# A change to a kernel

A Trainium2 kernel in raw Bass. Each change is traced through the code before it is run; then its result is given, and at the end why.

## The inputs

From the reference program:

~~~python
D_MODEL = 1024
BATCH = 1
SEQ = 256
DEPTH = 2
CHUNK = 64
EPS = 1e-6
LRU_WIDTH = D_MODEL
LRU_BLOCKS = 16
LRU_BLOCK_DIM = LRU_WIDTH // LRU_BLOCKS
LRU_CONV = 4
LRU_C = 8.0
RET_QK_DIM = 256
RET_V_DIM = 512
RET_HEADS = D_MODEL // RET_QK_DIM
RET_QK = RET_HEADS * RET_QK_DIM
RET_V = RET_HEADS * RET_V_DIM
ROPE_BASE = 10000.0
SC_WIDTH = D_MODEL
SC_CONV = 3
D_FF = 2816
SPLIT_SIZES = (LRU_WIDTH, LRU_WIDTH, RET_QK, RET_QK, RET_V, RET_V,
               SC_WIDTH, SC_WIDTH, SC_WIDTH, 3 * D_MODEL)
MIX_IN = sum(SPLIT_SIZES)
DEPTH_2 = 1
HEAD_DIM = 64
N_HEADS_A = 8
N_KV_A = 2
GROUP_A = N_HEADS_A // N_KV_A
WINDOW_A = 128
N_HEADS_B = 8
DILATED_PATTERNS = ((128, 1), (512, 4), (2048, 16))
WIDTH_A = N_HEADS_A * HEAD_DIM
WIDTH_B = N_HEADS_B * HEAD_DIM
D_MIX = WIDTH_A + WIDTH_B
KV_WIDTH_A = N_KV_A * HEAD_DIM
D_IN_PROJ = WIDTH_A + 2 * KV_WIDTH_A + 3 * WIDTH_B
N_BIAS_HEADS = N_HEADS_A + N_HEADS_B
NUM_BUCKETS = 32
MAX_DISTANCE = 1024
D_FF_2 = 4 * D_MODEL
def setup_inputs(seed=0):
    out = dict(first_inputs(seed))
    for name, value in second_inputs(seed + 1).items():
        if name != "x":
            out[name + "_2"] = value
    return out
def setup_inputs(seed=0):
    import zlib
    import numpy as np
    out = dict(_drawn_inputs(seed))
    spreads = {}
    factors = {'lru_b_a': 8.0,
     'lru_b_x': 8.0,
     'ffn2_pre_g': 3.499,
     'ffn2_post_g': 4.916,
     'g_pre_mix_2': 3.913,
     'sink_a_2': 8.0,
     'g_out_a_2': 33.301,
     'g_out_b_2': 34.359,
     'g_post_mix_2': 17.157,
     'g_pre_mlp_2': 20.73,
     'g_post_mlp_2': 26.655,
     'b_ple_gate_2': 38.738,
     'g_post_ple_2': 36.418}
    for name, (base, spread) in spreads.items():
        noise = np.random.default_rng([zlib.crc32(name.encode()), seed]).standard_normal(out[name].shape)
        drawn = base * np.exp(spread * noise) if base else spread * noise
        out[name] = __import__('jax').numpy.asarray(drawn.astype(out[name].dtype))
    for name, factor in factors.items():
        out[name] = (out[name] * factor).astype(out[name].dtype)
    return out
~~~

## The kernel

This version passes the check below. Parts that the changes do not touch are left out, as marked.

~~~python
from contextlib import ExitStack
import numpy as np
import concourse.bass as bass
from concourse import mybir
F32 = mybir.dt.float32
F32R = mybir.dt.float32r
I32 = mybir.dt.int32
ALU = mybir.AluOpType
ACT = mybir.ActivationFunctionType
AX_X = mybir.AxisListType.X
ds = bass.ds
P = 128
S = 256
D = 1024
# ... lines 15 to 20 left out
TT = S // P
KD = D // P
SLOTC = 256
FFN_PAIRS = D_FF // SLOTC
FIRST_PAIRS = 8
# ... lines 26 to 30 left out
STAGES = [("xa", 4), ("q", 4), ("k", 4), ("ya", 4), ("v0", 4), ("ga", 4), ("v1", 4), ("lru_out", 4), ("g", 8),
# ... lines 32 to 42 left out
MC = {"xa": 0, "ya": 1024, "q": 2048, "k": 3072, "v": 4096, "g": 6144, "sb": 8192, "sc": 9216,
# ... lines 44 to 56 left out
ENDS = {next(s for s, n in enumerate(TILES_BY) if n >= 16 * i + 16): 4 + i for i in range(5)}
# ... lines 58 to 65 left out
G_UP, G_GATE = len(ENTRY) - 2, len(ENTRY) - 1
THREE_ROWS, THREE_HEADS = range(1, G_UP), range(1, G_UP - 1)
HEADSLOT = {}
for _g, _c in enumerate(ENTRY):
    for _i in range(3 if _g in THREE_HEADS else 2):
        HEADSLOT[_c + _i] = (_g, _i)
ASIDE = {_c + 1: _g for _g, _c in enumerate(ENTRY)}
# ... lines 73 to 81 left out
def due(n):
    if n in HEADSLOT or n - 1 in ASIDE or n - 1 in HEADSLOT and HEADSLOT[n - 1][1] == 2:
        return None
    return n + 2 if n + 2 < B_END and n + 2 not in ASIDE and n + 2 not in LENT else None
def split_order():
    order = [0, 1, 2, 3, 4]
    for n in range(2, B_END):
# ... lines 89 to 94 left out
        if n + 1 in ENTRY:
            order += [m for m in (n + 3, n + 4, n + 5) if m < B_END]
            if n + 3 in HEADSLOT:
# ... lines 98 to 100 left out
POS = {n: i for i, n in enumerate(ORDER)}
# ... lines 102 to 110 left out
    def __init__(self, sem, per, primed=0):
        self.sem, self.per, self.primed = sem, per, primed
    def at(self, l, k):
        return l * self.per + (self.primed + k)
class Chain:
    def __init__(self, eng, sem):
        self.eng, self.sem, self.n = eng, sem, 0
# ... lines 118 to 145 left out
def build(nc, t, out, scratch):
    ctx = ExitStack()
    with ctx:
# ... lines 149 to 152 left out
        def signal(name, per, primed=0):
            return Signal(sem(name), per, primed)
# ... lines 155 to 162 left out
        with ExitStack() as shared:
            a0 = shared.enter_context(nc.sbuf_tensor("a0", [P, 8 * (S + 3)], F32))
# ... lines 165 to 168 left out
        act2 = sb("act2", [P, 2, 512])
        mul2 = sb("mul2", [P, 2, 512])
# ... lines 171 to 184 left out
        ps = ctx.enter_context(nc.psum_tensor("ps", [P, 8, 512], F32))
# ... lines 186 to 189 left out
        rows, bias_rows = a1[0:32, D:2 * D], a0[0:32, 0:D]
# ... lines 191 to 220 left out
            return [a.rearrange("p (k n) -> p k n", n=512) for a in parts(n)]
        def half_bank(e, tt):
            return ps[:, (2 + 2 * e) % 4 + tt, :]
        def columns_of(a, e, tt):
            return by_token(a)[:, tt, 512 * e:512 * e + 512]
        def ret_bank(i):
            return ps[:, 4 if i else 7, :]
        def row_view(n):
            return [a.rearrange("p (k n) -> p k n", n=D) for a in parts(n)]
        raw_loaded = [sem(f"raw_loaded{i}") for i in range(RAW)]
        heads_done = sem("heads_done")
        split_done = sem("split_done")
        slot_used = sem("slot_used")
        x_loaded = [sem(f"x_loaded{i}") for i in range(TT)]
        x_ready = signal("x_ready", 4, -4)
        pre_sum = signal("pre_sum", 4)
        pre_scale = signal("pre_scale", 2)
        pre_gained = signal("pre_gained", 4)
        pre_scaled = signal("pre_scaled", 4)
        u_turned = signal("u_turned", 4)
        u_head = signal("u_head", 4)
# ... lines 242 to 248 stand in the diff
        post_scale = signal("post_scale", 2, -2)
        gain_loaded = signal("gain_loaded", 16, -16)
        pre_gain_loaded = signal("pre_gain_loaded", 16, -16)
        first_row_loaded, ones_ready, first_spread = sem("first_row_loaded"), sem("ones_ready"), sem("first_spread")
        act_ready = signal("act_ready", 2 * FFN_PAIRS, 2)
        mul_ready = signal("mul_ready", 2 * FFN_PAIRS, 2)
        h_ready = signal("h_ready", 2 * FFN_PAIRS)
        gate_summed = signal("gate_summed", 2 * FFN_PAIRS)
        gate_low = signal("gate_low", 2 * FFN_PAIRS)
        up_low = signal("up_low", 2 * FFN_PAIRS)
        vec_turned, vec_ready = sem("vec_turned"), sem("vec_ready")
        lru_w_loaded = signal("lru_w_loaded", 4 * 16)
        xa_ready = signal("xa_ready", 4)
        xc_ready = signal("xc_ready", KD)
        lru_gates = signal("lru_gates", KD)
        lru_acts = signal("lru_acts", KD)
        gated_x = signal("gated_x", KD, 2)
        decays_ready = signal("decays_ready", 1)
        roots_ready = signal("roots_ready", 1)
        q_ready = signal("q_ready", 4)
        k_ready = signal("k_ready", 4)
# ... lines 270 to 342 left out
                        k, c = k0 + 4 * (j % per), c0 + 512 * (j // per)
                        src = w[:, k:k + 4, c:c + 512]
                    elif name in MC:
                        src = w_mix_in[:, l * KD:l * KD + KD, MC[name] + SLOTC * j:MC[name] + SLOTC * (j + 1)]
                    else:
                        src = w_out[name][:, l * KD + 2 * j:l * KD + 2 * j + 2, :]
                    SOURCE[n] = src
        for j in range(9):
            SOURCE[B_IN + j] = b_w["w_in"][:, :, SLOTC * IN_COLUMNS[j]:SLOTC * (IN_COLUMNS[j] + 1)]
        for j in range(4):
            SOURCE[B_O + j] = b_w["w_o"][:, 2 * j:2 * j + 2, :]
            SOURCE[B_GATE + j] = b_w["w_ple_gate"][:, 2 * j:2 * j + 2, :]
        for part in range(2):
            up, down = (B_UP, B_DN) if part == 0 else (B_UP2, B_DN2)
            for j in range(8):
                c, k = SLOTC * (8 * part + j), 2 * (8 * part + j)
                SOURCE[up + j] = b_w["w_up"][:, :, c:c + SLOTC]
                SOURCE[down + j + (down + j >= B_PLE)] = b_w["w_down"][:, k:k + 2, :]
        SOURCE[B_PLE] = b_w["w_ple_proj"][:, 0:2, :]
        def size(n):
            return 2048
        def row_bank(g, q):
            return ps[:, q if g == G_UP else 4 + q, :]
        def turned(g, tt, half):
            return ps[:, 4 + 2 * tt + half, :]
        def third_rows(tt):
            return act2[:, 1, S * tt:S * tt + S]
        def plain_gate(l, which, p):
            return p == 0 or p == 1 and 3 * l + 2 * which in THREE_HEADS
        def band(h):
            return (a1 if h % BANDS < 5 else a2)[:, (h % 5) * BIASW:(h % 5 + 1) * BIASW]
        def attended(h, tt):
            return ps[:, 6 + h // 4 % 2, S * tt + 64 * (h % 4):S * tt + 64 * (h % 4) + 64]
        def wide_halves(bank):
            return [ps[:, bank:bank + 2, S * i:S * i + S] for i in range(2)]
        def bcast(row, n):
            return row.broadcast_to([P, n])
        VECTORS = [(slice(v, v + NV * (DEPTH - 1) + 1, NV), slice(0, D), t[name]) for v, name in (
            (V_CB, "lru_conv_b"), (V_BA, "lru_b_a"), (V_BX, "lru_b_x"), (V_LAM, "lru_lambda"))]
        for l in range(DEPTH):
            VECTORS += [(slice(l * NV + V_CW, l * NV + V_CW + 4), slice(0, D), t["lru_conv_w"][l]),
                        (slice(l * NV + V_SW, l * NV + V_SW + 3), slice(0, D), t["sc_conv_w"][l])]
        def load_vectors(queue, vectors, loaded):
            for part, cols, src in vectors:
                queue.dma_start(rows[part, cols], src).then_inc(loaded, 16)
        def of_layer(l):
            return vec[:, :, l * NV:l * NV + NV]
        def halves(q):
            return slice(512 * (q % 2), 512 * (q % 2) + 512)
        block = ctx.enter_context(nc.Block())
        @block.sync
        def _(sp):
            for tt in range(TT):
                sp.dma_start(x[:, tt, :], t["x"].rearrange("b (t p) d -> p (b t) d", p=P)[:, tt, :]).then_inc(x_loaded[tt], 16)
            for i, n in enumerate(ORDER):
# ... lines 398 to 408 left out
        def _(pool):
# ... lines 410 to 450 left out
            for l in range(DEPTH):
# ... lines 452 to 478 left out
                for m, name in enumerate(("lru_w_a", "lru_w_x")):
# ... lines 480 to 511 left out
            for kind in range(2):
                for tt in range(TT):
                    pool.wait_ge(b["attn_sum"], 4 * kind + 3 + tt)
                    i, first = 2 * kind + tt, 4 * kind + tt
                    own.done(nc.gpsimd.tensor_scalar(attn_ms[:, i:i + 1], attn_ss[:, first:first + 1],
                                                     attn_ss[:, first + 2:first + 3], EPS, ALU.add, ALU.add))
# ... lines 518 to 535 left out
        def _(act):
            A = nc.scalar.activation
            own = Chain(act, act_own)
            def head(n, only=None):
# ... lines 540 to 544 left out
                for c in range(2):
                    if only is None or only == c:
                        part = slice(c * size(n) // 2, (c + 1) * size(n) // 2)
                        A(parts(n)[0][:, part], raw[i % RAW][:, part], ACT.Copy).then_inc(heads_done, 1)
# ... lines 549 to 560 left out
                  accum_out=post_ss[:, q:q + 1]).then_inc(post_sum.sem, 1)
            def pre_squares(g, tt):
                for q in (2 * tt, 2 * tt + 1):
                    if g == 0:
                        act.wait_ge(x_loaded[tt], 16)
                    else:
                        act.wait_ge(x_ready.sem, x_ready.at(g, q + 1))
                    A(a5[:, 512 * q:512 * q + 512], x[:, tt, halves(q)], ACT.Square, scale=D ** -0.5,
                      accum_out=pre_ss[:, q:q + 1]).then_inc(pre_sum.sem, 1)
            def u_heads(g, tt):
                for half in range(2):
                    act.wait_ge(u_turned.sem, u_turned.at(g, 2 * tt + half + 1))
                    A(u_hi[:, 4 * half:4 * half + 4, P * tt:P * tt + P],
                      turned(g, tt, half).rearrange("p (k n) -> p k n", n=P), ACT.Copy).then_inc(u_head.sem, 1)
            def head_copy(g, tt):
                if tt == 0:
                    act.wait_ge(head_mm.sem, head_mm.at(g, 1))
                else:
                    act.wait_ge(slot_used, ENTRY[g] + 2)
                A(mul2[:, tt, :], ps[:, 4 + 2 * tt, :], ACT.Copy).then_inc(head_rows.sem, 1 if g in THREE_HEADS else 2)
            def third_copy(g, tt):
                if tt == 0:
                    act.wait_ge(head_mm.sem, head_mm.at(g, 2))
                else:
                    act.wait_ge(slot_used, ENTRY[g] + 3)
                A(third_rows(tt), ps[:, 5 + 2 * tt, 0:S], ACT.Copy).then_inc(head_rows.sem, 1)
            def boundary(g, by):
                post_square(g, 0, by)
                post_square(g, 1, by)
                pre_squares(g, 0)
                post_square(g, 2, by)
                post_square(g, 3, by)
                u_heads(g, 0)
                head(ENTRY[g] + 2)
                pre_squares(g, 1)
                u_heads(g, 1)
                head_copy(g, 0)
                head(ENTRY[g] + 3)
                head(ENTRY[g] + 4)
                head_copy(g, 1)
            def long_boundary(g, by):
                n = ENTRY[g]
                post_square(g, 0, by)
                post_square(g, 1, by)
                pre_squares(g, 0)
                head(n + 2)
                post_square(g, 2, by)
                u_heads(g, 0)
                post_square(g, 3, by)
                pre_squares(g, 1)
                head(n + 3)
                u_heads(g, 1)
                head_copy(g, 0)
                head(n + 4)
                if g in THREE_HEADS:
                    third_copy(g, 0)
                head_copy(g, 1)
                if g in THREE_HEADS:
                    third_copy(g, 1)
# ... lines 620 to 626 stand in the diff
                pair = FFN_PAIRS * which + p
                n = base + (2 * p if p < FIRST_PAIRS else FFN_IN2 + 2 * (p - FIRST_PAIRS))
                emptied(n)
                act.wait_ge(mul_ready.sem, mul_ready.at(l, pair - 1))
                if plain_gate(l, which, p):
                    A(act2[:, pair % 2, :], ps[:, 4 + 2 * p, :], ACT.Silu).then_inc(act_ready.sem, 1)
                else:
                    A(act2[:, pair % 2, :].rearrange("p (a n) -> p a n", a=2), wide_halves(0)[1], ACT.Copy)\
                     .then_inc(gate_low.sem, 1)
            def silu_of_sum(l, which, p):
                pair = FFN_PAIRS * which + p
                act.wait_ge(gate_summed.sem, gate_summed.at(l, pair + 1))
                A(act2[:, pair % 2, :], act2[:, pair % 2, :], ACT.Silu).then_inc(act_ready.sem, 1)
            def up_lows(l, which, base, p):
                pair = FFN_PAIRS * which + p
                emptied(base + (2 * p if p < FIRST_PAIRS else FFN_IN2 + 2 * (p - FIRST_PAIRS)) + 1)
                act.wait_ge(h_ready.sem, h_ready.at(l, pair - 1))
                A(mul2[:, pair % 2, :].rearrange("p (a n) -> p a n", a=2), wide_halves(2)[1], ACT.Copy)\
                 .then_inc(up_low.sem, 1)
            def feed_forward(l, which, base):
                for p in range(FFN_PAIRS):
                    n = base + (2 * p if p < FIRST_PAIRS else FFN_IN2 + 2 * (p - FIRST_PAIRS))
# ... lines 649 to 652 left out
                    if plain_gate(l, which, p):
# ... lines 654 to 663 left out
                    if p == FIRST_PAIRS - 1:
                        for r in range(FIRST_PAIRS):
                            ahead(base + 2 * FIRST_PAIRS + r)
                            early(base + 2 * FIRST_PAIRS + r)
                            if which == 0 and l == 0 and r == 1:
                                act.wait_ge(angles, 1)
                                for r2, wave in enumerate((sin2, cos2)):
# ... lines 671 to 676 left out
            def mix_heads(l, e):
                for tt in range(TT):
                    act.wait_ge(mix_turned.sem, mix_turned.at(l, 2 * e + tt + 1))
                    A(u_hi[:, 4 * e:4 * e + 4, P * tt:P * tt + P], half_bank(e, tt).rearrange("p (k n) -> p k n", n=P),
                      ACT.Copy).then_inc(mix_head.sem, 1)
            def mixer(l):
                lv = of_layer(l)
                for name, count in STAGES:
                    for j in range(count):
# ... lines 686 to 688 left out
                        pair = slice(2 * j, 2 * j + 2)
                        pv = ps[:, bank, :].rearrange("p (a n) -> p a n", a=2)
                        c = m - GATE0
                        if 0 <= c < KD:
# ... lines 693 to 699 left out
                            A(act2[:, 0, S * (c % 2):S * (c % 2) + S], ps[:, 4 + c % 4, S:2 * S], ACT.Sigmoid,
# ... lines 701 to 703 left out
                        if name in ("g", "sc") and (m - 35) % 2 == 0 and 0 <= (m - 35) // 2 < HEADS:
                            h = (m - 35) // 2
                            act.wait_ge(ret_turned.sem, ret_turned.at(l, h + 1))
                            for i in range(2):
                                A(h_hi[:, 4 * h + 2 * i:4 * h + 2 * i + 2, :], ret_bank(i).rearrange("p (k n) -> p k n", n=S),
                                  ACT.Copy).then_inc(ret_head.sem, 1)
                        if (name, j) in (("sc_out", 3), ("mix_out", 1)):
                            mix_heads(l, 0 if name == "sc_out" else 1)
                        if name == "g" and j % 2 == 1:
# ... lines 713 to 716 left out
                            for tt in range(TT):
                                own.done(A(act2[:, 1, :], ps[:, 5 + tt, :], ACT.Square, accum_out=ret_ss[:, tt:tt + 1]))
# ... lines 719 to 721 left out
                        if name in ("xa", "ya", "sc") or name in ("ga", "g", "gb", "gc") and j % 2 == 1:
                            emptied(n)
                        if name == "xa":
                            pv = ps[:, 4 + j if j < 3 else bank, :].rearrange("p (a n) -> p a n", a=2)
                            A(xa_pad[:, pair, 3:3 + S], pv, ACT.Copy).then_inc(xa_ready.sem, 1)
                        elif name == "ya":
                            A(tiles(a2)[:, pair, :], pv, ACT.Gelu_apprx_tanh).then_inc(gelu_ready.sem, 1)
# ... lines 729 to 732 left out
                        elif name in V_HALF and j == 3:
                            emptied(n)
                            act.wait_ge(oa_ready.sem, oa_ready.at(l, 4))
                            A(v_rows[0][:, D * V_HALF[name]:D * V_HALF[name] + D], ps[:, 4:6, :].rearrange("p a n -> p (a n)"),
                              ACT.Copy).then_inc(v_ready0.sem, 1)
# ... lines 738 to 743 left out
                        elif name == "sc":
                            A(tiles(a1)[:, pair, :], pv, ACT.Copy).then_inc(sc_ready.sem, 1)
# ... lines 746 to 784 left out
            def projected(j):
                emptied(B_IN + j)
                if HOME[j] is None:
                    A(v_attn[:, :, S * (j // 8):S * (j // 8) + S], ps[:, IN_BANK[j], :].rearrange("p (t n) -> p t n", t=TT),
                      ACT.Copy).then_inc(b["proj_ready"], 1)
                else:
                    a, o = HOME[j]
                    A(a[:, o:o + 512], ps[:, IN_BANK[j], :], ACT.Copy).then_inc(b["proj_ready"], 1)
# ... lines 793 to 795 left out
            def turned_copy(h):
# ... lines 797 to 799 left out
                A(mul2[:, h % 2, :], ps[:, 4 + h % 2, :], ACT.Copy).then_inc(b["exps_t"], 1)
# ... lines 801 to 807 left out
            def out_head(kind, tt, bank):
                act.wait_ge(b["o_turned"], 2 * kind + tt + 1)
                A(h_hi[:, 4 * kind:4 * kind + 4, P * tt:P * tt + P], ps[:, bank, :].rearrange("p (k n) -> p k n", n=P),
                  ACT.Copy).then_inc(b["o_head"], 1)
# ... lines 812 to 820 left out
            for s in range(NHEAD):
# ... lines 822 to 829 left out
                for tt in range(TT):
                    c = 4 * (s % 2) + tt
                    A(act2[:, s % 2, S * tt:S * tt + S], act2[:, s % 2, S * tt:S * tt + S], ACT.Exp,
# ... lines 833 to 856 left out
            for part in range(2):
                for j in range(16 + part):
                    n = (B_UP if part == 0 else B_UP2) + j
                    ahead(n)
                    if n == B_DN2 + 4:
                        act.wait_ge(b["p_turned"], 1)
                        A(u_hi[:, 0:2, :], ps[:, 0, :].rearrange("p (a n) -> p a n", a=2), ACT.Copy).then_inc(b["p_head"], 1)
                    if n == B_PLE:
                        act.wait_ge(slot_used, n + 1)
                        for tt in range(TT):
                            A(ple[:, tt, :], ps[:, 2 * tt:2 * tt + 2, :].rearrange("p a n -> p (a n)"), ACT.Copy)\
                             .then_inc(b["ple_rows"], 1)
                    if j < 8:
                        p = 8 * part + j
                        emptied(n)
                        if p >= 2:
                            act.wait_ge(b["sq_ready"], p - 1)
                        if p < 2:
                            A(act2[:, p % 2, :], ps[:, 4 + p, :], ACT.Copy).then_inc(b["relu_low"], 1)
                        else:
                            A(act2[:, p % 2, :].rearrange("p (a n) -> p a n", a=2), wide_halves(2 * (p % 2))[1], ACT.Copy)\
# ... lines 878 to 888 left out
                A(a3[:, 512 * q:512 * q + 512], a3[:, 512 * q:512 * q + 512], ACT.Sigmoid).then_inc(b["gate_ready"], 1)
                act.wait_ge(b["gated"], q + 1)
                A(a5[:, 512 * q:512 * q + 512], a3[:, 512 * q:512 * q + 512], ACT.Square, scale=D ** -0.5,
                  accum_out=post_ss[:, q:q + 1]).then_inc(b["ple_sum"], 1)
        @block.vector
        def _(dve):
            V = nc.vector
            own = Chain(dve, dve_own)
            def rest(n, only=None):
                i = POS[n]
                for c in range(2):
                    if only is None or only == c:
                        part = slice(c * size(n) // 2, (c + 1) * size(n) // 2)
                        dve.wait_ge(heads_done, 2 * i + c + 1)
                        V.tensor_tensor(parts(n)[1][:, part], raw[i % RAW][:, part], parts(n)[0][:, part], ALU.subtract)\
                         .then_inc(split_done, 1)
            def ahead(n):
                if due(n) is not None:
                    rest(due(n))
            def early(n):
                if n in EARLY:
# ... lines 910 to 916 stand in the diff
                dve.wait_ge(post_sum.sem, post_sum.at(g, q + 1))
                V.tensor_tensor(rescaled[:, q // 2, halves(q)], row_bank(g, q), gain_row[:, halves(q)], ALU.mult)\
                 .then_inc(gained.sem, 1)
            def add(g, q):
                tt = q // 2
                dve.wait_ge(post_scale.sem, post_scale.at(g, tt + 1))
                dve.wait_ge(gained.sem, gained.at(g, 2 * tt + 2))
                V.scalar_tensor_tensor(x[:, tt, halves(q)], rescaled[:, tt, halves(q)], post_rs[:, tt:tt + 1],
                                       x[:, tt, halves(q)], ALU.mult, ALU.add).then_inc(x_ready.sem, 1)
            def pre_gains(g, tt):
                for q in (2 * tt, 2 * tt + 1):
                    if g > 0:
                        dve.wait_ge(x_ready.sem, x_ready.at(g, q + 1))
                    V.tensor_tensor(rescaled[:, tt, halves(q)], x[:, tt, halves(q)], pre_gain[:, halves(q)], ALU.mult)\
                     .then_inc(pre_gained.sem, 1)
            def pre_scales(g, tt):
                dve.wait_ge(pre_scale.sem, pre_scale.at(g, tt + 1))
                for q in (2 * tt, 2 * tt + 1):
                    dve.wait_ge(pre_gained.sem, pre_gained.at(g, q + 1))
                    V.tensor_scalar(rescaled[:, tt, halves(q)], rescaled[:, tt, halves(q)], pre_rs[:, tt:tt + 1], None,
                                    ALU.mult).then_inc(pre_scaled.sem, 1)
# ... lines 938 to 967 left out
            def long_boundary(g):
# ... lines 969 to 989 left out
                if g in THREE_HEADS:
# ... lines 991 to 994 left out
            def hidden(l, which, base, p):
                pair = FFN_PAIRS * which + p
                n = base + (2 * p if p < FIRST_PAIRS else FFN_IN2 + 2 * (p - FIRST_PAIRS)) + 1
                emptied(n)
                dve.wait_ge(act_ready.sem, act_ready.at(l, pair + 1))
                up = mul2[:, pair % 2, :]
                if p == 0:
                    V.tensor_tensor(up, ps[:, 5, :], act2[:, pair % 2, :], ALU.mult).then_inc(mul_ready.sem, 1)
                else:
                    dve.wait_ge(up_low.sem, up_low.at(l, pair + 1))
                    pairs = up.rearrange("p (a n) -> p a n", a=2)
                    own.done(V.tensor_tensor(pairs, wide_halves(2)[0], pairs, ALU.add))
                    V.tensor_tensor(up, up, act2[:, pair % 2, :], ALU.mult).then_inc(mul_ready.sem, 1)
                dve.wait_ge(mul_ready.sem, mul_ready.at(l, pair + 1))
                k = slice(2 * p, 2 * p + 2) if p < FIRST_PAIRS else slice(2 * (p - FIRST_PAIRS), 2 * (p - FIRST_PAIRS) + 2)
                split(mul2[:, pair % 2, :].rearrange("p (a n) -> p a n", a=2), h_hi[:, k, :], h_lo[:, k, :], h_ready.sem)
            def gate_sum(l, which, p):
                pair = FFN_PAIRS * which + p
                if not plain_gate(l, which, p):
                    dve.wait_ge(gate_low.sem, gate_low.at(l, pair + 1))
                    gate = act2[:, pair % 2, :].rearrange("p (a n) -> p a n", a=2)
                    V.tensor_tensor(gate, wide_halves(0)[0], gate, ALU.add).then_inc(gate_summed.sem, 1)
                else:
                    dve.sem_inc(gate_summed.sem, 1)
# ... lines 1019 to 1042 left out
            def rope(l, j, bank, dst, sig):
# ... lines 1044 to 1046 left out
                V.tensor_tensor(mul2[:, 0, :].rearrange("p (a n) -> p a n", a=2), pv, c3, ALU.mult)
                own.done(V.tensor_tensor(mul2[:, 1, :].rearrange("p (a n) -> p a n", a=2), pv, s3, ALU.mult))
                V.tensor_tensor(dst[:, 2 * j, :], mul2[:, 0, 0:S], mul2[:, 1, S:2 * S], ALU.subtract)
                own.done(V.tensor_tensor(dst[:, 2 * j + 1, :], mul2[:, 0, S:2 * S], mul2[:, 1, 0:S], ALU.add))
# ... lines 1051 to 1067 left out
            def mixer(l):
                lv = of_layer(l)
                for name, count in STAGES:
                    for j in range(count):
# ... lines 1072 to 1074 left out
                        pair = slice(2 * j, 2 * j + 2)
                        pv = ps[:, bank, :].rearrange("p (a n) -> p a n", a=2)
                        c = m - GATE0
                        if 0 <= c < KD:
                            dve.wait_ge(lru_acts.sem, lru_acts.at(l, c + 1))
                            V.tensor_tensor(tiles(a1)[:, c, :], tiles(a1)[:, c, :], act2[:, 0, S * (c % 2):S * (c % 2) + S],
# ... lines 1081 to 1088 left out
                                dve.wait_ge(ret_out.sem, ret_out.at(l, h - 1))
                            V.tensor_tensor(probs[:, h % 2, :], ps[:, 4, 0:384], decay[:, h, :], ALU.mult)\
                             .then_inc(ret_probs.sem, 1)
                        if name in ("g", "sc") and (m - 34) % 2 == 0 and 0 <= (m - 34) // 2 < HEADS:
                            h = (m - 34) // 2
                            dve.wait_ge(ret_scale.sem, ret_scale.at(l, h + 1))
                            dve.wait_ge(g_ready.sem, g_ready.at(l, 2 * h + 2))
                            if h >= 1:
                                dve.wait_ge(ret_turned.sem, ret_turned.at(l, h))
                            for tt in range(TT):
                                ins = V.scalar_tensor_tensor(mul2[:, tt, :], ps[:, 5 + tt, :], ret_rs[:, tt:tt + 1],
                                                             columns_of(a2, h % 2, tt), ALU.mult, ALU.mult)
                            ins.then_inc(ret_scaled.sem, 1)
                        if name in ("g", "sc") and (m - 35) % 2 == 0 and 0 <= (m - 35) // 2 < HEADS:
                            h = (m - 35) // 2
                            for i in range(2):
                                dve.wait_ge(ret_head.sem, ret_head.at(l, 2 * h + i + 1))
                                ks = slice(4 * h + 2 * i, 4 * h + 2 * i + 2)
                                ins = V.tensor_tensor(h_lo[:, ks, :], ret_bank(i).rearrange("p (k n) -> p k n", n=S),
                                                      h_hi[:, ks, :], ALU.subtract)
                            ins.then_inc(ret_ready.sem, 1)
                        if (name, j) in (("sc_out", 3), ("mix_out", 1)):
# ... lines 1111 to 1117 stand in the diff
                            for c in (2 * i, 2 * i + 1):
                                own.done(V.tensor_scalar(tiles(a1)[:, c, :], xa_pad[:, c, 3:3 + S],
                                                         lv[:, c, V_CW + 3:V_CW + 4], lv[:, c, V_CB:V_CB + 1],
                                                         ALU.mult, ALU.add))
                                for tap in (2, 1, 0):
                                    ins = V.scalar_tensor_tensor(tiles(a1)[:, c, :], xa_pad[:, c, tap:tap + S],
                                                                 lv[:, c, V_CW + tap:V_CW + tap + 1], tiles(a1)[:, c, :],
                                                                 ALU.mult, ALU.add)
                                    if tap:
                                        own.done(ins)
                                ins.then_inc(xc_ready.sem, 1)
                        if name == "q":
                            if j == 0:
                                dve.wait_ge(sines, 2)
                            dve.wait_ge(slot_used, n + 1)
                            rope(l, j, bank, q_t, q_ready)
                        elif name == "k":
                            dve.wait_ge(slot_used, n + 1)
                            rope(l, j, bank, k_t, k_ready)
                        if REC0 <= m < REC0 + 4:
                            if m == REC0:
                                dve.wait_ge(decays_ready.sem, decays_ready.at(l, 1))
# ... lines 1140 to 1151 left out
                        elif name == "sh":
# ... lines 1153 to 1156 left out
                            V.tensor_tensor(prod_pad[:, pair, 2:2 + S], pv, tiles(a1)[:, pair, :], ALU.mult)\
# ... lines 1158 to 1166 left out
                        elif name == "ret_out" and j % 4 == 3:
# ... lines 1168 to 1170 left out
                            for tt in range(TT):
                                acc = columns_of(a5, e, tt)
                                own.done(V.tensor_tensor(mul2[:, tt, :], half_bank(e, tt), columns_of(a4, e, tt), ALU.mult))
                                V.tensor_tensor(acc, acc, mul2[:, tt, :], ALU.add).then_inc(ret_added.sem, 1)
                        elif name == "sb":
                            dve.wait_ge(slot_used, n + 1)
                            own.done(V.tensor_tensor(tiles(a1)[:, pair, :], pv, tiles(a1)[:, pair, :], ALU.mult))
                            split(tiles(a1)[:, pair, :], h_hi[:, pair, :], h_lo[:, pair, :], oc_ready.sem)
                        elif name == "sc_out" and j % 2 == 1:
# ... lines 1180 to 1182 left out
                            for tt in range(TT):
                                acc = columns_of(a5, e, tt)
                                own.done(V.tensor_tensor(mul2[:, tt, :], half_bank(e, tt), columns_of(a4, e, tt), ALU.mult))
                                V.tensor_tensor(acc, acc, mul2[:, tt, :], ALU.add).then_inc(mixed.sem, 1)
# ... lines 1187 to 1215 left out
            for r, shift in enumerate((0.0, 0.25)):
# ... lines 1217 to 1267 left out
            for s in range(NHEAD):
# ... lines 1269 to 1273 left out
                for tt in range(TT):
                    o = P * tt + S - 1
                    bias = band(s)[:, o:o - S if o >= S else None:-1]
                    ins = V.scalar_tensor_tensor(act2[:, s % 2, S * tt:S * tt + S], ps[:, 2 + s % 2, S * tt:S * tt + S], 0.125,
# ... lines 1278 to 1281 left out
                own.done(V.tensor_reduce(small[:, 24 + c:26 + c], act2[:, s % 2, :].rearrange("p (t n) -> p t n", t=2),
# ... lines 1283 to 1313 left out
            for part in range(2):
                for j in range(16 + part):
# ... lines 1316 to 1321 left out
                    if j < 8:
# ... lines 1323 to 1326 left out
                        else:
                            low = act2[:, p % 2, :].rearrange("p (a n) -> p a n", a=2)
                            V.tensor_tensor(low, wide_halves(2 * (p % 2))[0], low, ALU.add).then_inc(b["relu_summed"], 1)
                            dve.wait_ge(b["relu_summed"], p + 1)
                        V.scalar_tensor_tensor(mul2[:, p % 2, :], act2[:, p % 2, :], 0.0, act2[:, p % 2, :], ALU.max,
                                               ALU.mult).then_inc(b["sq_ready"], 1)
                        dve.wait_ge(b["sq_ready"], p + 1)
                        split(mul2[:, p % 2, :].rearrange("p (a n) -> p a n", a=2), h_hi[:, 2 * j:2 * j + 2, :],
# ... lines 1335 to 1382 left out
        def _(pe):
# ... lines 1384 to 1386 left out
            def column_slot(n, dst, act_hi, act_lo, k0=0, first=True, last=True):
                hi, lo = col_view(n)
                for a, k in [(a, k) for a in range(2) for k in range(KD)]:
# ... lines 1390 to 1392 left out
                    M(dst[a], hi[:, k, c], act_hi[:, k0 + k, :], start=first and k == 0, stop=False)
# ... lines 1394 to 1405 left out
            def row_part(n, ks, act_hi, act_lo, tts, first, last, bank0):
                hi, lo = row_view(n)
                for i, k in enumerate(ks):
# ... lines 1409 to 1412 left out
                    for tt in tts:
                        tok = slice(P * tt, P * tt + P)
                        f, e = first and i == 0, last and i == len(ks) - 1
                        for a, (stat, mov) in enumerate(((act_hi, hi), (act_hi, lo), (act_lo, hi))):
# ... lines 1417 to 1420 left out
            def row_slot(n, ks, act_hi, act_lo, first, last, bank0=4):
                row_part(n, ks, act_hi, act_lo, range(TT), first, last, bank0).then_inc(slot_used, 1)
            def last_rows(n, k0, act_hi, act_lo, done, bank0=4, ready=None, late=None):
                for tt in range(TT):
# ... lines 1425 to 1433 left out
                    for half in range(2):
                        for k in range(2):
                            if tt == 0 and half == 0:
                                split_part(n + 1, k)
                            for a, (stat, mov) in enumerate(((act_hi, hi), (act_hi, lo), (act_lo, hi))):
# ... lines 1439 to 1441 left out
            def long_rows(g, n, k0, act_hi, act_lo, waits):
                for tt in range(TT):
# ... lines 1444 to 1453 left out
                    for half in range(2):
                        for k in range(2):
                            if tt == 0 and half == 0:
                                split_part(n + 2, k)
                            for a, (stat, mov) in enumerate(((act_hi, hi), (act_hi, lo), (act_lo, hi))):
# ... lines 1459 to 1477 left out
            def head_slot(g, i, tt, turn_at=None):
                n = ENTRY[g] + i
                hi, lo = col_view(n)
                tok = slice(P * tt, P * tt + P)
                dst = ps[:, 4 + 2 * tt, S * i:S * i + S] if i < 2 else ps[:, 5 + 2 * tt, 0:S]
                for k in range(KD):
                    if k % 4 == 0:
                        split_part(n, k // 4)
                        pe.wait_ge(u_ready.sem, u_ready.at(g, 2 * tt + k // 4 + 1))
                    if k == turn_at:
                        turn(g, 1)
                    for a, (stat, mov) in enumerate(((u_hi, hi), (u_hi, lo), (u_lo, hi))):
                        ins = M(dst, stat[:, k, tok], mov[:, k, :], start=k == 0 and a == 0, stop=k == KD - 1 and a == 2)
                return ins
            def enter(g):
                if g not in THREE_ROWS:
                    turn(g, 0)
                head_slot(g, 0, 0)
                if g in THREE_HEADS:
                    head_slot(g, 1, 0).then_inc(head_mm.sem, 1)
                    head_slot(g, 2, 0, turn_at=4).then_inc(head_mm.sem, 1)
                else:
# ... lines 1500 to 1526 stand in the diff
                    wide_slot(n + 1, 2)
            def feed_forward(l, which, base):
                for p in range(1, FIRST_PAIRS):
                    pair_slots(l, which, base, p)
                    if which == 1 and l == DEPTH - 1 and p == 4:
                        pe.wait_ge(consts_loaded, 48)
                        M(ps[0:NHEAD, 4, 0:REL], table, onehot, start=True, stop=True).then_inc(rel_done, 1)
                if which == 1 and l == DEPTH - 1:
                    pe.wait_ge(rel_ready, 1)
                for p in range(FIRST_PAIRS):
                    pe.wait_ge(h_ready.sem, h_ready.at(l, FFN_PAIRS * which + (FIRST_PAIRS if p == FIRST_PAIRS - 2 else p + 1)))
                    row_slot(base + 2 * FIRST_PAIRS + p, (2 * p, 2 * p + 1), h_hi, h_lo, p == 0, False)
                    if which == 0 and l == 0 and p == FIRST_PAIRS - 2:
                        for loaded, count in zip(vec_loaded, (3, len(VECTORS) - 3)):
                            pe.wait_ge(loaded, 16 * count)
                        for k in range(KD):
                            ins = nc.tensor.transpose(ps[:, 0, NVEC * k:NVEC * k + NVEC], rows[0:NVEC, P * k:P * k + P],
                                                      ident[0:NVEC, 0:NVEC])
                        ins.then_inc(vec_turned, 1)
                if which == 0 and l == 0:
                    pe.wait_ge(vec_ready, 1)
                for p in range(FIRST_PAIRS, FFN_PAIRS):
                    pair_slots(l, which, base, p)
                first = FFN_PAIRS * which + FIRST_PAIRS
                long_rows(3 * l + 1 + 2 * which, base + FFN_OUT2, 0, h_hi, h_lo,
                          [[(h_ready.sem, h_ready.at(l, first + i + 1))] * TT for i in range(3)])
# ... lines 1553 to 1585 left out
            def turn_head(l, h):
# ... lines 1587 to 1589 left out
                for e in range(4):
                    for tt in range(TT):
                        o = S * (e % 2) + P * tt
                        ins = nc.tensor.transpose(ret_bank(e // 2)[:, o:o + P], mul2[:, tt, P * e:P * e + P], ident[:, :])
                ins.then_inc(ret_turned.sem, 1)
            EMPTIED = {"xa": xa_ready, "q": q_ready, "k": k_ready, "ya": gelu_ready, "ga": ga_ready, "lru_out": acc_ready,
                       "sc": sc_ready, "sh": sh_ready, "gb": gb_ready, "ret_out": ret_added,
                       "sb": oc_ready, "gc": gc_ready}
            BEFORE = {"q": "xa", "k": "q", "ya": "k", "ga": "ya", "lru_out": "ga", "g": "lru_out",
                      "sh": "sc", "gb": "sh", "ret_out": "gb", "sb": "ret_out", "gc": "sb", "sc_out": "gc"}
            def half_slot(n, k0, act_hi, act_lo, e, first, last):
                hi, lo = half_view(n)
                for i in range(4):
                    if i % 2 == 0:
                        split_part(n, i // 2)
                    for tt in range(TT):
                        tok = slice(P * tt, P * tt + P)
                        for a, (stat, mov) in enumerate(((act_hi, hi), (act_hi, lo), (act_lo, hi))):
                            ins = M(half_bank(e, tt), stat[:, k0 + i, tok], mov[:, i, :], start=first and i == 0 and a == 0,
# ... lines 1609 to 1635 left out
            def mixer(l):
                for name, count in STAGES:
                    for j in range(count):
                        n = l * SLOTS + AT[name] + j
                        m = AT[name] + j - MIX0
                        if n in HEADSLOT:
# ... lines 1642 to 1649 left out
                            if name == "v1" and j == 0:
                                pe.wait_ge(v_ready0.sem, v_ready0.at(l, 1))
                                pe.wait_ge(v_ready1.sem, v_ready1.at(l, 1))
                            row_slot(n, (2 * j, 2 * j + 1), u_hi, u_lo, j == 0, j == 3)
                        elif name == "mix_out":
                            if j == 0:
                                pe.wait_ge(mix_ready.sem, mix_ready.at(l, 2))
                                pe.wait_ge(ret_ready.sem, ret_ready.at(l, HEADS))
                                row_slot(n, (0, 1), u_hi, u_lo, True, False)
                                turn_mixed(l, 1)
                            elif j == 1:
                                second = [(mix_ready.sem, mix_ready.at(l, 3 + tt)) for tt in range(TT)]
                                long_rows(3 * l + 2, n, 2, u_hi, u_lo, [None, second, second])
                        elif name in ROW_FORM:
                            row_form(l, name, j)
                            if name == "sc_out" and j == 2:
                                turn_mixed(l, 0)
                        else:
                            if name == "sc":
                                pe.wait_ge(g_ready.sem, g_ready.at(l, j + 5))
                            elif name == "q" and j == 3:
                                pe.wait_ge(xa_ready.sem, xa_ready.at(l, 4))
# ... lines 1672 to 1680 stand in the diff
            pe.wait_ge(ones_ready, 1)
            for half in range(2):
                ins = M(ps[:, 4 + half, :], ones, first_row[:, 512 * half:512 * half + 512], start=True, stop=True)
            ins.then_inc(first_spread, 1)
            pe.wait_ge(ident_ready, 1)
            keep_warm(24)
            for l in range(DEPTH):
                enter(3 * l)
                feed_forward(l, 0, l * SLOTS)
                enter(3 * l + 1)
                mixer(l)
                enter(3 * l + 2)
                feed_forward(l, 1, l * SLOTS + FFN2)
            enter(G_UP - 1)
            def projection(first, last):
                for tile in range(first, last):
                    j, a, k = 3 + tile // 16, tile // 8 % 2, tile % 8
                    n, v = B_IN + j, j in (5, 8)
                    hi, lo = col_view(n)
                    dst = ps[:, IN_BANK[j], S * a:S * a + S]
                    if a == 0 and k % 4 == 0:
# ... lines 1702 to 1715 left out
            def logits(first):
                if first >= 2:
                    pe.wait_ge(b["logits"], first)
                for tt in range(TT):
                    for h in (first, first + 1):
# ... lines 1721 to 1731 left out
            def turn_exps(h):
# ... lines 1733 to 1735 left out
                for kt in range(2):
                    for tt in range(TT):
                        ins = nc.tensor.transpose(ps[:, 4 + h % 2, S * kt + P * tt:S * kt + P * tt + P],
                                                  act2[:, h % 2, S * tt + P * kt:S * tt + P * kt + P], ident[:, :])
                ins.then_inc(b["turned"], 1)
            def weigh(h):
# ... lines 1742 to 1745 left out
                for tt in range(TT):
                    for kt in range(2):
                        ins = M(attended(h, tt), mul2[:, h % 2, S * kt + P * tt:S * kt + P * tt + P],
# ... lines 1749 to 1756 left out
            def out_rows(k, tt):
# ... lines 1758 to 1768 left out
                for c, (stat, mov) in enumerate(((h_hi, hi), (h_hi, lo), (h_lo, hi))):
# ... lines 1770 to 1775 left out
            turn_back(G_UP - 1, (0, 1))
# ... lines 1777 to 1828 left out
            for part in range(2):
                for j in range(8):
                    p = 8 * part + j
                    n = (B_UP if part == 0 else B_UP2) + j
                    if n not in HEADSLOT:
# ... lines 1834 to 1836 left out
                    if p == 2:
                        turn_back(G_UP, (4, 5))
# ... lines 1839 to 1889 left out
~~~

## The check

Each version is built for the chip and then run in the instruction-level simulator with its race detector on. The run must end, and the outputs must be finite and agree with the reference within bounds. A version can fail by a data race, a semaphore race, a deadlock, NaN or inf, wrong values, a read of memory that it has not written, or a refusal by the build. The simulator fills memory that was never written with NaN and refuses most reads of bytes that still belong to an earlier tile.

## Change 1, to the kernel above

~~~diff
--- before.py
+++ after.py
@@ -242,7 +242,7 @@
         u_ready = signal("u_ready", 4)
         head_mm = signal("head_mm", 2)
         head_rows = signal("head_rows", 4)
-        head_turned = signal("head_turned", 1)
+        head_turned = signal("head_turned", 2)
         rows_done = signal("rows_done", 3, -3)
         post_sum = signal("post_sum", 4, -4)
         gained = signal("gained", 4, -4)
@@ -620,7 +620,8 @@
                     head(n + 5)
             def emptied(n):
                 if n in HEADSLOT:
-                    act.wait_ge(head_turned.sem, head_turned.at(HEADSLOT[n][0], 1))
+                    g, i = HEADSLOT[n]
+                    act.wait_ge(head_turned.sem, head_turned.at(g, 2 if i == 2 else 1))
                 else:
                     act.wait_ge(slot_used, n + 1)
             def silu(l, which, base, p):
@@ -910,7 +911,8 @@
                     rest(EARLY[n])
             def emptied(n):
                 if n in HEADSLOT:
-                    dve.wait_ge(head_turned.sem, head_turned.at(HEADSLOT[n][0], 1))
+                    g, i = HEADSLOT[n]
+                    dve.wait_ge(head_turned.sem, head_turned.at(g, 2 if i == 2 else 1))
                 else:
                     dve.wait_ge(slot_used, n + 1)
             def gain_half(g, q):
@@ -1111,7 +1113,7 @@
                             mix_rests(l, 0 if name == "sc_out" else 1)
                         ahead(n)
                         if (name, j) == ("xa", 2):
-                            emptied(n)
+                            emptied(n - 2)
                             own.done(V.memset(xa_pad[:, :, 0:3], 0.0))
                         for i in {("xa", 2): (0, 1), ("xa", 3): (2,), ("q", 0): (3,)}.get((name, j), ()):
                             dve.wait_ge(xa_ready.sem, xa_ready.at(l, i + 1))
@@ -1500,27 +1502,28 @@
                     head_slot(g, 1, 0, turn_at=6).then_inc(head_mm.sem, 2)
                 for i in range(3 if g in THREE_HEADS else 2):
                     head_slot(g, i, 1).then_inc(slot_used, 1)
-            def turn_back(g, banks):
-                for tt in range(TT):
-                    pe.wait_ge(head_rows.sem, head_rows.at(g, 2 * tt + 2))
-                for i, bk in enumerate(banks):
+            def turn_back(g, banks, first=0):
+                pe.wait_ge(head_rows.sem, head_rows.at(g, 3 if g in THREE_HEADS and first == 0 else 4))
+                for i, bk in enumerate(banks, first):
                     for tt in range(TT):
                         rows = mul2[:, tt, S * i:S * i + S] if i < 2 else third_rows(tt)
                         for a in range(2):
                             o = S * a + P * tt
                             ins = nc.tensor.transpose(ps[:, bk, o:o + P], rows[:, P * a:P * a + P], ident[:, :])
-                ins.then_inc(head_turned.sem, 1)
+                ins.then_inc(head_turned.sem, 1 if g in THREE_HEADS else 2)
             def pair_slots(l, which, base, p):
                 pair = FFN_PAIRS * which + p
                 n = base + (2 * p if p < FIRST_PAIRS else FFN_IN2 + 2 * (p - FIRST_PAIRS))
                 if p > 1:
-                    pe.wait_ge(gate_summed.sem, gate_summed.at(l, pair))
+                    if not plain_gate(l, which, p - 1):
+                        pe.wait_ge(gate_summed.sem, gate_summed.at(l, pair))
                     wide_slot(n, 0)
                     pe.wait_ge(mul_ready.sem, mul_ready.at(l, pair))
                     wide_slot(n + 1, 2)
                 elif plain_gate(l, which, p):
+                    turn_back(3 * l + 2 * which, (4, 5))
                     wide_slot(n + 1, 2)
-                    turn_back(3 * l + 2 * which, (4, 5, 6))
+                    turn_back(3 * l + 2 * which, (6,), 2)
                 else:
                     wide_slot(n, 0)
                     turn_back(3 * l + 2 * which, (4, 5))
@@ -1672,9 +1675,11 @@
                             elif name not in ("xa", "q"):
                                 before = EMPTIED[BEFORE[name]]
                                 pe.wait_ge(before.sem, before.at(l, j + 1))
+                            if name == "xa":
+                                turn_back(3 * l + 1, (4, 5))
                             column_slot(n, bank((2 + j) % 4), u_hi, u_lo)
                             if name == "xa" and j == 3:
-                                turn_back(3 * l + 1, (4, 5, 6))
+                                turn_back(3 * l + 1, (6,), 2)
                         if name in ("g", "sc") and (m - 34) % 2 == 0 and 0 <= (m - 34) // 2 < HEADS:
                             turn_head(l, (m - 34) // 2)
             pe.wait_ge(first_row_loaded, 16)
~~~

### Trace

1. The diff, hunk by hunk.
- `head_turned` goes from 1 to 2 counts per boundary g.
- ACT `emptied` waits for count 2 when the head slot has i == 2, otherwise for count 1.
- DVE `emptied` gets the same rule.
- The DVE memset of `xa_pad[:, :, 0:3]` at ("xa", 2) waits on slot n - 2 (i = 0), not on slot n.
- `turn_back` gains `first`. It waits for `head_rows` 3 or 4 and increments `head_turned` by 1 (three-head g) or 2.
- `pair_slots` skips the `gate_summed` wait when pair p - 1 was plain. At p == 1 it now turns banks 4 and 5, runs the wide slot on banks 2-3, then turns bank 6.
- The mixer turns banks 4 and 5 before the xa column slot, and bank 6 after it.

2. Which g have three heads? The l loop enters g = 0..5, and `enter(G_UP - 1)` follows it, so G_UP = 7 and `THREE_HEADS` = 1..5. The printed `turn_back` calls are g = 0 from the else arm of `pair_slots`; g = 2, 3, 5 from its plain arm; g = 1, 4 from the mixer; and g = 6 and 7 with two banks. Increments per g are 2 for g = 0, 6, 7 and 1 + 1 for g = 1..5. `at(g, k)` is 2g + k, so for g = 2 the first turn brings 5 and the second 6. The totals match. If xa j = 0..2 also reached the new `turn_back`, the count would break. Those n are in `HEADSLOT` (`ENTRY[g] + 0..2`), and the mixer branches on `if n in HEADSLOT:` first, so only j = 3 reaches the call.

3. Does `head_rows` 3 cover what the first turn needs? `long_boundary` on ACT runs `head_copy(g, 0)`, `third_copy(g, 0)`, `head_copy(g, 1)`, `third_copy(g, 1)`, each adding 1 for a three-head g. The Trainium skill's PSUM page calls the ScalarE queue strict FIFO. Count 3 therefore means bank 4 is read, bank 5 columns 0:S are read, bank 6 is read, and both halves of `mul2` are written. The first turn writes banks 4 and 5 and reads only `mul2`. The remaining `third_copy(g, 1)` reads bank 7, which is untouched. The second turn waits for 4, then writes bank 6. These PSUM accesses are ordered.

4. Is the skipped `gate_summed` wait covered? It is skipped at p == 2 when p = 1 was plain. `wide_slot(n, 0)` then writes banks 0-1. Pair 1's gate lies in bank 6 (`ps[:, 4 + 2 * p, :]`), so pair 1 has no reader in banks 0-1. The row banks of these boundaries are 4 + q. The last gate sum on banks 0-1 belongs to the preceding feed-forward, whose hidden values were waited on in `long_rows`. No conflict appears.

5. The memset: slot n - 2 is i = 0, so it waits for the first turn. It writes columns 0:3 of `xa_pad`, while ACT writes columns 3 onward. The turns read `mul2` and `act2`, not a0. Nothing printed makes the remaining turn relevant to those bytes.

6. What does the second turn read? For i = 2, `rows` is `third_rows(tt)`, that is `act2[:, 1, S * tt:S * tt + S]`. The second turn therefore reads all of `act2[:, 1, :]`. In the old code one increment came after all three heads were turned, so every `emptied` on a head slot also protected `act2[:, 1, :]`. Now count 1 protects `mul2` only. The question is whether any writer of `act2[:, 1, :]` passes on count 1.

7. First feed-forward with three heads, l = 1, which = 0, g = 3. `silu` p = 0 has pair = 0 and writes `act2[:, 0, :]`. p = 1 has pair 1 and writes `act2[:, 1, :]`, but its n = base + 2 is i = 2, so it waits for count 2. That case is ordered.

8. Second feed-forward, l = 0, which = 1, g = 2. FFN_PAIRS = 2816 // 256 = 11. At p = 0, pair = 11 and pair % 2 = 1. `A(act2[:, pair % 2, :], ps[:, 4 + 2 * p, :], ACT.Silu)` writes `act2[:, 1, :]`, exactly the third rows. Its waits are:
- `emptied(n)` with n = base, i = 0: `head_turned` >= 2*2 + 1 = 5, met by the first turn alone.
- `mul_ready.at(0, 10)` = 2 + 10 = 12. `mul_ready` is bumped by real work, and a priming of 2 puts this at the multiply of pair 9, which lies in the earlier feed-forward.

Neither wait covers the second turn.

9. PE order at that point is `turn_back(2, (4, 5))`, incrementing to 5; then `wide_slot(n + 1, 2)`; then `turn_back(2, (6,), 2)`, which reads `act2[:, 1, :]` and increments to 6. The whole wide slot stands between the release and the read. The silu is released as the wide slot begins.

10. Could something else hold the silu back? The ACT queue orders it after `third_copy(g, 1)`, but that is the producer, not the PE reader. `ahead(base)` does nothing for a head slot, since `due` returns None there. Lines 649-652 and 654-663 are left out, so a further wait there cannot be excluded; the printed `silu` carries only the two waits above, and the diff adds none. The `head_rows` wait of 4 orders the reader after `third_copy`, not before the silu. The PE read and the ACT write of the same SBUF bytes stay unordered. If the silu lands first, PE transposes activated gate values of pair 11 into bank 6 as the gate of pair 12.

11. The same happens at l = 1, which = 1, g = 5: pair 11 again, and count 11 releases it while 12 marks the end of the read.

12. On DVE, `hidden` at p = 0 of which = 1 writes `mul2[:, 1, :]` after n = base + 1 (i = 1), count 1. The first turn has finished with `mul2` by then and the second does not read it, so this is ordered. In the mixer, ACT copies of xa j = 0, 1 write `xa_pad` from banks 4 and 5, and j = 2 waits for count 2 before bank 6. No `act2` write is seen there before the second turn.

13. Weighing: counts, PSUM banks and `mul2` hold up. The fault is the parity of pair 11: the early release lets the silu overwrite `act2[:, 1, :]` before the postponed third transpose reads it. No deadlock comes earlier. Wrong values would follow from the same overwrite, but the race detector should report the unordered SBUF access first, at g = 2. The forecast is a data race.

Verdict before the run: it fails with a data race (chance of passing: 5 in 100).

### Result

The version failed with a data race.

~~~text
RaceCondition: Single-core race (core 0)
WRITE(act2) without proper synchronization with prior op WRITE(act2) which is Activation instruction #397, but this WRITE is only synchronized with Activation instructions through #396.
Prior Instruction I-2005 : ACT Activation wait:S[slot_used]>=112 out=[dt.float32@act2_set+768:[[1024, 128], [1, 256]]] in=[dt.float32@ps_set+3584:[[4096, 128], [1, 256]], 0, 1, 0] func=ActivationFunctionType.Copy  update:S[head_rows]++1
Current Instruction I-2012 : ACT Activation wait:S[mul_ready]>=12 out=[dt.float32@act2_set+512:[[1024, 128], [1, 512]]] in=[dt.float32@ps_set+2048:[[4096, 128], [1, 512]], 0, 1, 0] func=ActivationFunctionType.Silu  update:S[act_ready]++1
~~~

## Trying a fix

Step 8 found the missing wait. I-2012, the pair-11 silu, writes `act2` from +512; I-2005 is `third_copy(2, 1)` at +768, on the same queue yet unsynchronized: the first turn waits for `head_rows` 3, not 4. `silu` must wait for count 2, which also protects step 9's transpose read.

~~~diff
--- before.py
+++ after.py
@@ -628,5 +628,5 @@
                 pair = FFN_PAIRS * which + p
                 n = base + (2 * p if p < FIRST_PAIRS else FFN_IN2 + 2 * (p - FIRST_PAIRS))
-                emptied(n)
+                emptied(n + 2 if p == 0 and pair % 2 == 1 else n)
                 act.wait_ge(mul_ready.sem, mul_ready.at(l, pair - 1))
                 if plain_gate(l, which, p):
~~~

For g = 2 and 5, slot `n + 2` has i = 2, so the silu waits for `head_turned` 6 and 12. That count follows `head_rows` 4 and the last read of `third_rows`. A deadlock is unlikely: before the change the same silu also waited until the wide slot and all the turns were done. The split release stays for the other users. The remaining risk is a second early release in left-out lines, which weighs little. Chance of passing: 88 in 100.

The patched version passed the check.

The run confirms that count 2 orders the silu of pair 11 well enough for the check; the patched version was not run on a chip. The patch is a cure, since it also closes the open PE read of the third rows. It gives up the early release of the p = 0 silu at g = 2 and 5. At g = 3 that silu writes half 0 and keeps count 1. The other hunks were not tested alone.

## Why change 1 failed

The deciding rule comes from the message: for the check, queue position on ACT does not count as synchronization between two writes of the same bytes; a wait or an explicit drain must cover the completion of the first. In the passing kernel the single `head_turned` increment followed a wait for all four `head_rows` counts and the third transposes, so any count on a head slot covered both the last copy and the last read.

On a chip. This kernel was not run on a chip.

The trace in hindsight. The forecast of a data race was right. Step 8 decided it, with the missing wait. The pair predicted was the PE read against the silu, while the message names two ACT writes.

Step 10 leaned on the ACT queue to order the silu after `third_copy(g, 1)`, which the check does not accept, so step 13 missed the reported pair. The PE/ACT pair rests on the same missing count; the message does not report it, and the patched version orders it too.

Step 10 also left open a further wait in the omitted lines. The result settles that none covers the last copy.

To carry over, for the check. When one completion count is split so that a slot is released earlier, list every buffer the old count protected and check each writer behind the early count against the last write and last read of those bytes; for the check, that includes overwrites by the same engine, if it is not TensorE.
